# A change to a kernel

A Trainium2 kernel in Tile. Each change is traced through the code before it is run; then its result is given, and at the end why.

## The inputs

From the reference program:

~~~python
D_MODEL = 1024
BATCH = 1
SEQ = 512
DEPTH = 1
N_META = 16
ATTN_HEADS = 4
ATTN_HEAD_DIM = 64
ATTN_VALUE_DIM = 2 * ATTN_HEAD_DIM
ATTN_WIDTH = ATTN_HEADS * ATTN_VALUE_DIM
CONV_WIDTH = D_MODEL - ATTN_WIDTH
CONV_K = 3
MIX_WIDTH = ATTN_WIDTH + CONV_WIDTH
IN_PROJ_WIDTH = 3 * ATTN_WIDTH + 3 * CONV_WIDTH
N_EXPERTS = 16
EC_CAPACITY_FACTOR = 2
D_FF_EXPERT = 2 * D_MODEL
ROPE_THETA = 10000.0
Q_BLOCK = 128
NORM_EPS = 1e-6
DEPTH_2 = 2
CHUNK = 64
N_MEM = 256
N_A_LAYERS = DEPTH_2 // 2
N_B_LAYERS = DEPTH_2 - N_A_LAYERS
EPS = 1e-6
M_HEADS = 4
M_HEAD_DIM = D_MODEL // M_HEADS
M_WIDTH = M_HEADS * M_HEAD_DIM
CONV_W = 4
B_HEADS = 8
QK_NOPE = 128
QK_ROPE = 64
QK_HEAD = QK_NOPE + QK_ROPE
V_HEAD = 128
B_WIDTH = B_HEADS * V_HEAD
Q_LORA = 384
KV_LORA = 256
MEM_HEADS = 4
MEM_HEAD_DIM = 128
MEM_WIDTH = MEM_HEADS * MEM_HEAD_DIM
A_IN = 2 * M_WIDTH + 3 * M_WIDTH + 2 * M_HEADS + 2 * MEM_WIDTH
B_IN = Q_LORA + B_WIDTH + 2 * MEM_WIDTH
A_MIX = M_WIDTH + MEM_WIDTH
def setup_inputs(seed=0):
    out = dict(first_inputs(seed))
    for name, value in second_inputs(seed + 1).items():
        if name != "x":
            out[name + "_2"] = value
    return out
def setup_inputs(seed=0):
    import zlib
    import numpy as np
    out = dict(_drawn_inputs(seed))
    spreads = {}
    factors = {'lambda_q1': 8.0,
     'attn_subln_g': 4.578,
     'ffn_norm_g': 4.658,
     'a_norm_2': 6.581,
     'a_conv_b_2': 64.0,
     'a_ig_bias_2': 200.0,
     'a_h_norm_2': 8.0,
     'b_norm_2': 8.0,
     'b_q_lat_norm_2': 8.0,
     'b_q_gain_2': 8.0,
     'kv_norm_2': 8.0,
     'kv_lat_norm_2': 8.0,
     'k_gain_2': 8.0,
     'mem_norm_2': 8.0,
     'mem_q_gain_2': 8.0,
     'mem_k_gain_2': 8.0}
    for name, (base, spread) in spreads.items():
        noise = np.random.default_rng([zlib.crc32(name.encode()), seed]).standard_normal(out[name].shape)
        drawn = base * np.exp(spread * noise) if base else spread * noise
        out[name] = __import__('jax').numpy.asarray(drawn.astype(out[name].dtype))
    for name, factor in factors.items():
        out[name] = (out[name] * factor).astype(out[name].dtype)
    return out
~~~

## The kernel

This version passes the check below. Parts that the changes do not touch are left out, as marked.

~~~python
import math
from contextlib import ExitStack, nullcontext
import numpy as np
import concourse.bass as bass
import concourse.tile as tile
from concourse import mybir
F32 = mybir.dt.float32
F32R = mybir.dt.float32r
BF16 = mybir.dt.bfloat16
I32 = mybir.dt.int32
AF = mybir.ActivationFunctionType
OP = mybir.AluOpType
# ... lines 13 to 23 left out
def consts():
    p = np.arange(128)
    out = {}
    out["c_ident"] = np.eye(128, dtype=np.float32)
    inv = (10000.0 ** (-np.arange(0, 64, 2, dtype=np.float64) / 64)).astype(np.float32)
    ang = (np.arange(L, dtype=np.float32)[None, :] * inv[p % 32][:, None]).astype(np.float32)
    sgn = np.where((p // 32) % 2 == 0, -1.0, 1.0).astype(np.float32)[:, None]
    out["c_rope"] = np.stack([np.cos(ang), np.sin(ang) * sgn], 1).astype(np.float32)
    pos = np.zeros((128, 2, 5), np.float32)
    for t, (m, c0) in enumerate(XT):
        n = c0 + np.arange(m)
        pos[:m, 0, t], pos[:m, 1, t] = n // 16 * 16, n % 16
    slot = np.broadcast_to(np.arange(1, CAP + 1, dtype=np.float32), (128, CAP))
# ... lines 37 to 43 stand in the diff
    out["c_iota"] = np.arange(128, dtype=np.float32)[None, :]
    out["c_misc"] = np.concatenate([pos.reshape(128, 10), slot], 1).astype(np.float32)
    return out
class Kern:
    def __init__(self, ctx, tc, A, dbg):
        self.ctx, self.tc, self.A, self.dbg = ctx, tc, A, dbg
        self.nc = tc.nc
        nc = self.nc
        self.n = 0
        self.cst = ctx.enter_context(tc.tile_pool(name="cst", bufs=1))
# ... lines 54 to 63 left out
    def load_vecs(self, pool):
# ... lines 65 to 74 left out
        for n, src in srcs.items():
            if src is None:
                continue
            k = src.shape[0] * src.shape[1] // 128
            nc.gpsimd.dma_start(rows[r:r + k], src.rearrange("a (c p) -> (a c) p", p=128))
# ... lines 80 to 82 left out
    def vecs(self, ps):
        pt = self.t(ps, [128, 512], F32, "T", 2)
        self.nc.tensor.transpose(pt[:, :128], self.vrows, self.ident)
# ... lines 86 to 93 left out
    def t(self, pool, shape, dt=F32, name=None, bufs=None):
        self.n += 1
        kw = {} if bufs is None else {"bufs": bufs}
        return pool.tile(shape, dt, name=name or f"t{self.n}", **kw)
    def stream(self, items):
        self.queue += items
    def w_dma(self):
# ... lines 101 to 103 left out
        src, shape, pool, bufs, gain = self.queue[i][:5]
        width, tag = 2048, "raw"
        if isinstance(pool, str):
            if ":" in pool:
                (pool, tag), width = pool.split(":"), 4 * L
# ... lines 109 to 120 left out
        self.nc.sync.dma_start(v, src)
        self.raws[i] = v
        return True
    def w_cv(self):
# ... lines 125 to 131 left out
        v = self.raws.pop(i)
# ... lines 133 to 137 left out
        for r in (slice(0, c), slice(c, a)):
# ... lines 139 to 143 left out
            with self.tc.issue_after(self.hold.ins) if self.hold is not None else nullcontext():
# ... lines 145 to 147 left out
                else:
                    for k in range(n):
                        self.split(hv[:, k], lv[:, k], v[:, r.start + k], gain[:, r.start + k:r.start + k + 1])
# ... lines 151 to 154 left out
    def w_get(self, ahead_cv=1, ahead_dma=4):
# ... lines 156 to 159 left out
        r = self.cvs.pop(i)
# ... lines 161 to 167 left out
    def split(self, h, l, src, gain=None):
        nc = self.nc
        if gain is None:
            nc.scalar.activation(h, src, AF.Copy)
            return nc.vector.tensor_sub(l, src, h.bitcast(F32))
        else:
            nc.scalar.activation(h, src, AF.Copy, scale=gain)
            return nc.vector.scalar_tensor_tensor(l, src, gain, h.bitcast(F32), op0=OP.mult, op1=OP.subtract)
    def mm(self, out, l, r, st, sp):
        self.last_mm = self.nc.tensor.matmul(out, l, r, start=st, stop=sp)
        if self.pin:
            self.tc.keep_in_program_order(self.last_mm)
    def tp(self, out, src, ident):
        i = self.nc.tensor.transpose(out, src, ident)
        if self.pin:
            self.tc.keep_in_program_order(i)
    def acc(self, out, terms):
        n = len(terms)
        for i, (l, r) in enumerate(terms):
            self.mm(out, l, r, i == 0, i == n - 1)
    def rsqrt(self, pool, v, name):
# ... lines 189 to 193 left out
        nc.vector.tensor_scalar(y.bitcast(I32), y.bitcast(I32), -1.0, float(0x5f3759df), op0=OP.mult, op1=OP.add)
        nc.vector.tensor_scalar_mul(v, v, -0.5)
        for _ in range(3):
            nc.vector.tensor_mul(t, y, y)
            nc.vector.tensor_mul(t, t, v)
            nc.vector.scalar_tensor_tensor(y, t, 1.5, y, op0=OP.add, op1=OP.mult)
        return y
    def rstd(self, pool, ms, n, name):
        p, k = ms.shape
        v = self.t(pool, [128, k], F32, name + "v", 2)[:p]
        self.nc.vector.tensor_scalar(v, ms, 1.0 / n, EPS, op0=OP.mult, op1=OP.add)
        return self.rsqrt(pool, v, name)
    def rsqrt_s(self, pool, v, name):
# ... lines 207 to 213 left out
        nc.vector.scalar_tensor_tensor(y, t, 1.5, y, op0=OP.add, op1=OP.mult)
        return y
    def rstd_a(self, pool, ms, n, name):
# ... lines 217 to 219 left out
        nc.scalar.activation(y, ms, AF.Ln, scale=1.0 / n, bias=self.eps[:p])
        nc.vector.tensor_scalar(v, ms, 1.0 / n, EPS, op0=OP.mult, op1=OP.add)
        nc.scalar.activation(y, y, AF.Exp, scale=-0.5)
        nc.vector.tensor_mul(t, y, y)
        nc.vector.scalar_tensor_tensor(t, t, -0.5, v, op0=OP.mult, op1=OP.mult)
        nc.vector.scalar_tensor_tensor(y, t, 1.5, y, op0=OP.add, op1=OP.mult)
        return y
class Halves:
    def __init__(self, t, n=4):
        self.t, self.n = t, n
    def __getitem__(self, ix):
        c, n = ix[1], self.n
        if isinstance(c, slice):
            h = c.start // n
            c = slice(c.start - n * h, c.stop - n * h)
# ... lines 235 to 237 left out
def chain(*gs_):
    for g in gs_:
        yield from g
# ... lines 241 to 254 left out
def block1(K):
# ... lines 256 to 258 left out
    ident = K.t(cst, [128, 128], F32, "ident")
    nc.scalar.dma_start(ident, A["c_ident"])
    K.ident = ident
    K.eps = K.t(cst, [128, 1], F32, "eps")
# ... lines 263 to 272 left out
    ps = ps_b1.__enter__()
# ... lines 274 to 284 left out
    nc.sync.dma_start(g_bc, A["mix_norm_g"].to_broadcast([128, D]))
# ... lines 286 to 295 left out
    def values(pair, w, t):
        m, c0 = XT[t]
        o = K.t(ps, [128, 512], F32, "P", 2)
        s = slice(pair * 256, pair * 256 + 256)
        if m < 128:
# ... lines 301 to 304 left out
            K.split(v_sb[0][:m, t, s], v_sb[1][:m, t, s], y)
            return
        K.acc(o[:m, :256], [(hT[a][:, k, c0:c0 + m], w[b][:, k, :]) for k in range(8) for a, b in TRIPLES])
        K.split(v_sb[0][:m, t, s], v_sb[1][:m, t, s], o[:m, :256])
# ... lines 309 to 311 left out
    for t in (0, 1, 4, 2, 3):
# ... lines 313 to 319 left out
        for hf in range(2):
            pt = K.t(ps, [128, 4, 128], F32, "T", 2)
            for c in range(4):
                cc = 4 * hf + c
                nc.tensor.transpose(pt[:, c, :m], hn[:m, cc * 128:(cc + 1) * 128], ident[:m, :m])
            cs = slice(4 * hf, 4 * hf + 4)
            K.split(hT[0][:, cs, c0:c0 + m], hT[1][:, cs, c0:c0 + m], pt[:, :, :m])
# ... lines 327 to 337 left out
    HALF = [slice(0, 264), slice(264, 528)]
# ... lines 339 to 347 left out
    def gen_qk(pair, which):
        w = K.w_get()
        for j in range(2):
            raw = K.t(p, [128, L], F32, "qraw", 2)
            sw = K.t(p, [128, L], F32, "sw", 2)
            t1 = K.t(p, [128, L], F32, "t1")
            def put(cs, o):
                nc.scalar.activation(raw[:, cs], o, AF.Copy)
                nc.vector.tensor_mul(t1[:, cs], raw[:, cs], rope[:, 0, cs])
            yield from proj_T(w, j, put)
            for b in range(4):
                nc.sync.dma_start(sw[32 * b:32 * b + 32], raw[32 * (b ^ 1):32 * (b ^ 1) + 32])
            nc.gpsimd.tensor_tensor(sw, sw, rope[:, 1], op=OP.mult)
            nc.vector.tensor_add(t1, t1, sw)
            if (which, 2 * pair + j) not in qk:
                qk[which, 2 * pair + j] = [K.t(p, [128, L], F32R, f"{which}{i}", 3) for i in range(2)]
            hl = qk[which, 2 * pair + j]
            K.split(hl[0], hl[1], t1, 0.125 if which == "q" else None)
    def gen_v(pair):
        w = K.w_get()
        for t in (0, 4, 1, 2, 3):
            values(pair, w, t)
            yield 2600
    def gen_conv(pair):
        ccs, us = [], []
        w = K.w_get()
        for j in range(2):
            c = K.t(p, [128, L], F32, "cc", 2)
            yield from proj_T(w, j, lambda cs, o: nc.scalar.activation(c[:, cs], o, AF.Copy))
            ccs.append(c)
        w = K.w_get()
        for j in range(2):
# ... lines 380 to 383 left out
            yield from proj_T(w, j, lambda cs, o: nc.vector.tensor_mul(u[:, cs.start + 1:cs.stop + 1], o, cv[:, cs]))
            wj = K.v("cw").rearrange("p (j c) -> p c j", j=3)[:, 2 * pair + j]
            nc.scalar.activation(cv, u[:, 0:L], AF.Copy, scale=wj[:, 0:1])
            nc.vector.scalar_tensor_tensor(cv, u[:, 1:L + 1], wj[:, 1:2], cv, op0=OP.mult, op1=OP.add)
            nc.vector.scalar_tensor_tensor(cv, u[:, 2:L + 2], wj[:, 2:3], cv, op0=OP.mult, op1=OP.add)
        w = K.w_get()
        for j in range(2):
            yield from proj_T(w, j, lambda cs, o: nc.vector.tensor_mul(mixed[:, 4 + 2 * pair + j, cs], o,
                                                                       ccs[j][:, cs]))
    def gen_attn(h):
# ... lines 394 to 397 left out
        def trans(a, t):
            m, c0 = XT[t]
            pt = K.t(ps, [128, 4, 128], F32, "T", 2)
            for kt in range(4):
                nc.tensor.transpose(pt[:, kt, :m], a[:m, XT[kt][1]:XT[kt][1] + 128], ident[:m, :m])
            K.split(aT[0][:, :, c0:c0 + m], aT[1][:, :, c0:c0 + m], pt[:, :, :m])
            if t == 4:
                pt = K.t(ps, [128, 4, 128], F32, "T", 2)
                nc.tensor.transpose(pt[:16, 0, :16], a[:16, 0:16], ident[:16, :16])
                K.split(aM[0][:, 0:16], aM[1][:, 0:16], pt[:16, 0, :16])
        pend = None
        for t in (4, 0, 1, 2, 3):
# ... lines 410 to 413 left out
            for i in range(2):
                r = slice(64 * i, 64 * i + 64)
                s = K.t(ps, [128, 2, 512], F32, "S", 2)
# ... lines 417 to 420 left out
                nc.scalar.activation(v2(e[:m]), s[:m, :, :264], AF.Exp, bias=mx[:m, i:i + 1], accum_out=sm[:m, i:i + 1])
# ... lines 422 to 427 left out
            nc.vector.scalar_tensor_tensor(es[0][:m], es[1][:m], rs[:m, 1:2], es[0][:m], op0=OP.mult, op1=OP.add)
# ... lines 429 to 437 left out
        for t in range(4):
            nc.tensor.transpose(pt[:16, t], am[:, t], ident)
        K.split(aM[0][:, 16:L], aM[1][:, 16:L], pt[:16].rearrange("p a b -> p (a b)"))
        yield 900
        o = K.t(ps, [128, 2, 512], F32, "S", 2)
        hs = slice(h * 128, h * 128 + 128)
# ... lines 444 to 454 left out
        for cs in HALF:
            s = K.t(ps, [128, 512], F32, "P", 2)[:, :264]
            K.mm(s, onesd, sq[:, cs], True, True)
            nc.scalar.activation(y[:, cs], s, AF.Ln, bias=K.eps)
            nc.vector.tensor_scalar_add(sq[:, cs], s, EPS)
        nc.scalar.activation(y, y, AF.Exp, scale=-0.5)
# ... lines 461 to 464 left out
        nc.vector.scalar_tensor_tensor(y, t, -3.0, y, op0=OP.add, op1=OP.mult)
        nc.vector.tensor_mul(mixed[:, h], mixed[:, h], y)
        yield 900
    run_gen(chain(gen_qk(0, "q"), gen_qk(0, "k")))
    lamv = K.t(p, [128, 4, 64], F32, "lamv")
    for i, n in enumerate(("lambda_q1", "lambda_q2", "lambda_k1", "lambda_k2")):
        nc.gpsimd.dma_start(lamv[:, i], A[n].to_broadcast([128, 64]))
# ... lines 472 to 487 left out
    K.p_pa = pa_b1
    route(K, mixed, pa)
def route(K, mixed, pa):
    nc, tc, A, ident = K.nc, K.tc, K.A, K.ident
    K.p_pm = tc.tile_pool(name="pm", bufs=1, side="right", reuse_waits="tile")
    K.pm = K.p_pm.__enter__()
    K.p_x1 = tc.tile_pool(name="ex1", bufs=1, side="right", reuse_waits="tile")
    K.pools["ex1"] = K.p_x1.__enter__()
    K.n0 = len(K.queue)
# ... lines 497 to 502 left out
    ps = ps_rt.__enter__()
    K.hn_d = nc.dram_tensor("hn_d", [L, D], F32, kind="Internal").ap()
    K.xs = [K.t(K.pm, [128, D], F32, f"x{t}") for t in range(4)]
# ... lines 506 to 509 left out
    K.iota = K.t(K.pm, [CAP, 128], F32, "iota")
# ... lines 511 to 595 left out
    K.mr_d = nc.dram_tensor("mr_d", [2, 128, 2, 512], F32, kind="Internal").ap()
    K.mk_d = nc.dram_tensor("mk_d", [2, 128, 4, 256], F32, kind="Internal").ap()
    K.mv_d = nc.dram_tensor("mv_d", [2, 128, 2, 512], F32, kind="Internal").ap()
# ... lines 599 to 608 left out
        K.hold = hi if n == 0 else None
        w = K.w_get()
        K.hold = None
# ... lines 612 to 630 left out
    K.p_pe = tc.tile_pool(name="ex", bufs=1, reuse_waits="tile")
# ... lines 632 to 639 left out
    src = affT
    nfull = (CAP - 1) // 8
    for _ in range(nfull):
        nc.vector.max(m8, src)
        nc.vector.match_replace(cur, m8, src, -1.0)
        src = cur
# ... lines 646 to 664 left out
        K.hold = nc.vector.tensor_tensor(oh[:m], misc[:m, 10:10 + CAP][:, None, :].to_broadcast([m, NE, CAP]),
                                sl[:m, t][:, :, None].to_broadcast([m, NE, CAP]), op=OP.is_equal)
# ... lines 667 to 681 left out
    xo = K.t(ps, [128, 512], F32, "R")
    xo = xo[:, :NE * 6].rearrange("p (e f) -> p e f", f=6)
    for e in range(NE):
        K.mm(xo[:CAP, e], xd[:, e], identr[:, 6 * e:6 * e + 6], True, True)
    K.idx = K.t(K.pm, [CAP, NE], I32, "idx")
    K.gate = K.t(K.pm, [CAP, NE], F32, "gate")
# ... lines 688 to 691 left out
    K.fi = K.t(K.pm, [CAP, 4, NE], F32, "fi")
    K.first = gather(K, 0)
    K.n_first = (K.n0 + K.n1, K.n0 + K.n1 + 2)
    nc.vector.tensor_add(K.gate, xs[:, :, 3], xs[:, :, 4])
    nc.vector.tensor_add(K.gate, K.gate, xs[:, :, 2])
    for t in range(4):
        nc.vector.tensor_scalar(K.fi[:, t], xs[:, :, 0], -float(NM + 128 * t), None, op0=OP.add)
# ... lines 699 to 703 left out
    mkv = [K.t(pc, [128, 2, 512], F32, n) for n in ("mk", "mv")]
    for j in range(4):
        hold, K.hold = K.hold, None if j < 2 else K.hold
        w = K.w_get(1 if j < 3 else 0, K.ring)
        K.hold = hold
        for t in range(2):
# ... lines 710 to 712 left out
            nc.scalar.activation(mkv[j // 2][:, t, j % 2 * 256:j % 2 * 256 + 256], o[:, :256], AF.Copy)
    for x, d in zip(mkv, (K.mr_d, K.mv_d)):
# ... lines 715 to 718 left out
def mem_load(K, gain, mt):
    K.nc.sync.dma_start(gain, K.A["mem_norm_2"][None, :].to_broadcast([128, D]))
    for t in range(2):
        K.nc.sync.dma_start(mt[t], K.A["mem_2"][0, 128 * t:128 * t + 128])
def mem_norm(K, p, gain, mt, ms, junk=None):
    junk = junk or K.t(p, [128, D], BF16, "junk")
    K.nc.scalar.activation(junk, mt, AF.Square, accum_out=ms)
    r = K.rstd(p, ms[:, :], D, "rs")
    K.nc.scalar.activation(mt, mt, AF.Copy, scale=r)
    K.nc.gpsimd.tensor_tensor(mt, mt, gain, op=OP.mult)
def mem_keys(K, p, l, mks):
    nc, A = K.nc, K.A
    gk = K.t(p, [128, 2, 128], F32, "mkg")
    nc.sync.dma_start(gk[:, 0], A["mem_k_gain_2"][l:l + 1].to_broadcast([128, 128]))
    nc.sync.dma_start(gk[:, 1], A["mem_q_gain_2"][l:l + 1].to_broadcast([128, 128]))
# ... lines 734 to 743 left out
    nc.gpsimd.tensor_tensor(mk, mk, r[:, :, None].to_broadcast([128, 8, 128]), op=OP.mult)
    nc.gpsimd.tensor_tensor(mk, mk, gk[:, 0:1].to_broadcast([128, 8, 128]), op=OP.mult)
    yield 0
def mem_keysT(K, p, ps, l, mk):
    nc = K.nc
    for t in range(2):
        mkT = K.t(p, [128, 4, 128], F32, "m_raw", 2)
        pt = K.t(ps, [128, 4, 128], F32, "T", 2)
        for i in range(4):
            nc.tensor.transpose(pt[:, i], mk[:, 4 * t + i], K.ident)
# ... lines 754 to 756 left out
def expert_items(K):
    A = K.A
    mkv = A["mem_w_kv_2"].rearrange("l (c p) n -> l p c n", p=128)
    mem = lambda l: [(mkv[l][:, :, 256 * j:256 * (j + 1)], (8, 256)) for j in range(4)]
# ... lines 761 to 774 left out
    K.ring = len(slots)
# ... lines 776 to 790 left out
def gather(K, e, xg=None):
    if e < K.ne:
        K.xg = K.t(K.pools["ex"], [CAP, D], F32, "xg") if xg is None else xg
        return K.nc.gpsimd.indirect_dma_start(out=K.xg, out_offset=None, in_=K.hn_d,
                                       in_offset=bass.IndirectOffsetOnAxis(ap=K.idx[:, e:e + 1], axis=0))
def experts(K):
    nc, tc, A, ident = K.nc, K.tc, K.A, K.ident
    ps_ex = tc.tile_pool(name="exps", bufs=1, space=PSUM, reuse_waits="tile")
    ps = ps_ex.__enter__()
# ... lines 800 to 804 left out
    def rows_66(src, dst):
        T = K.t(ps, [128, 2, 512], F32, "T")
        for c in range(8):
            K.tp(T[:, c // 4, (c % 4) * CAP:(c % 4 + 1) * CAP],
                                src[:, c * 128:(c + 1) * 128], ident[:CAP, :CAP])
        return K.split(dst[0], dst[1], T[:, :, :4 * CAP].rearrange("p a (c s) -> p a c s", s=CAP))
# ... lines 811 to 814 left out
    def gemm(o, x, kk, w, first, last):
        for c in range(2):
            k = kk + c
            for i, (a, b) in enumerate(TRIPLES):
                for n in range(2):
                    K.mm(o[:CAP, n], x(a, k), w[b][:, c, n * 512:(n + 1) * 512],
# ... lines 821 to 823 left out
    def sums(y, e, tags, after):
# ... lines 825 to 828 left out
        nc.vector.tensor_tensor(oh, K.iota[:, None, :].to_broadcast([CAP, 4, 128]),
                                K.fi[:, :, e:e + 1].to_broadcast([CAP, 4, 128]), op=OP.is_equal)
# ... lines 831 to 844 left out
    def mem_T(t):
        o = K.t(ps, [128, 2, 512], F32, "T")
        for c in range(8):
            K.tp(o[:, c // 4, c % 4 * 128:c % 4 * 128 + 128], K.mt[t][:, c * 128:c * 128 + 128], ident)
        if t == 0:
            K.memT = [K.t(K.pools["apre"], [128, 8, 256], F32R, f"memT{i}") for i in range(2)]
        K.split(*(x[:, :, 128 * t:128 * t + 128] for x in K.memT), o.rearrange("p a (c s) -> p (a c) s", s=128))
    xT = {}
    K.pin = True
    K.hold = gather_T(0)
    gather(K, 1)
    left = iter(())
    for e in range(K.ne):
        x = xT.pop(e)
# ... lines 859 to 901 left out
    K.pin = False
# ... lines 903 to 908 left out
        K.hold = K.last_y
# ... lines 910 to 919 left out
        K.hold = None
# ... lines 921 to 937 left out
def rows_T(K, ps, dst, src, cols):
    nc = K.nc
    for hf in range(2):
        pt = K.t(ps, [128, 4, 128], F32, "T", 2)
        for c in range(4):
            nc.tensor.transpose(pt[:, c], src[:, (4 * hf + c) * 128:(4 * hf + c + 1) * 128], K.ident)
        K.split(dst[0][:, 4 * hf:4 * hf + 4, cols], dst[1][:, 4 * hf:4 * hf + 4, cols], pt)
def mem_q(K, p, ps, w, hT, dst):
    nc, ident = K.nc, K.ident
# ... lines 947 to 949 left out
    for t in range(4):
        ts = slice(128 * t, 128 * t + 128)
# ... lines 952 to 958 left out
    nc.vector.tensor_scalar(v, ms, 128 * EPS, None, op0=OP.add)
    r = K.rsqrt(p, v, "m_rs").rearrange("p (t j) -> p t j", j=2)
    nc.vector.tensor_mul(q, q, r[:, :, :, None].to_broadcast([128, 4, 2, 128]))
    yield 0
    for j in range(2):
        o = K.t(ps, [128, 4, 128], F32, "T", 2)
        for t in range(4):
            nc.tensor.transpose(o[:, t], q[:, t, j], ident)
        d = dst(j)
        K.split(d[0], d[1], o)
# ... lines 969 to 973 left out
def mem_fetch(K, p, l, h, bufs=1, raw=("m_raw", 1)):
# ... lines 975 to 979 left out
    K.split(kv[0], kv[1], raw)
    return kv
def mem_attn(K, p, ps, kv, qT, dst, tp="m_pT"):
# ... lines 983 to 985 left out
    pT = [K.t(p, [128, 2, 512], F32R, f"{tp}{i}") for i in range(2)]
    for g in range(2):
        s = K.t(ps, [128, 2, 256], F32, "S", 2)
# ... lines 989 to 993 left out
        for t in range(2):
            nc.scalar.activation(e[:, t], s[:, t], AF.Exp, bias=st[:, 0, t:t + 1], accum_out=st[:, 1, t:t + 1])
        nc.vector.reciprocal(st[:, 2], st[:, 1])
        pt = K.t(ps, [128, 2, 2, 128], F32, "T", 2)
        for t in range(2):
            nc.scalar.activation(e[:, t], e[:, t], AF.Copy, scale=st[:, 2, t:t + 1])
            for c in range(2):
                nc.tensor.transpose(pt[:, c, t], e[:, t, 128 * c:128 * c + 128], K.ident)
        cols = slice(256 * g, 256 * g + 256)
        K.split(pT[0][:, :, cols], pT[1][:, :, cols], pt.rearrange("p c t s -> p c (t s)"))
        yield 1120
    o = K.t(ps, [128, 512], F32, "O", 1)
    K.acc(o, [(mvh[a][:, c], pT[b][:, c]) for c in range(2) for a, b in TRIPLES])
    nc.vector.scalar_tensor_tensor(dst, o, 0.5, dst, op0=OP.mult, op1=OP.mult)
    yield 1300
def silu2(K, p, dst, src):
    th = K.t(p, [128, 512], F32, "e", 3)
    K.nc.scalar.activation(th, src, AF.Tanh, scale=0.5)
    K.nc.vector.scalar_tensor_tensor(dst, th, 1.0, src, op0=OP.add, op1=OP.mult)
def softmax_T(K, p, ps, s, scale, nb):
# ... lines 1014 to 1022 left out
    nc.scalar.activation(e[:, :n], s, AF.Exp, bias=st[:, 1:2], scale=scale, accum_out=st[:, 2:3])
# ... lines 1024 to 1026 left out
    for c in range(nb):
        nc.tensor.transpose(pt[:, c], e[:, 128 * c:128 * c + 128], K.ident)
# ... lines 1029 to 1032 left out
def mm_part(K, acc, hT, k0, w, nk, first, last):
    for t in range(4):
        ts = slice(128 * t, 128 * t + 128)
        for k in range(nk):
            for i, (a, b) in enumerate(TRIPLES):
                K.mm(acc[t], hT[a][:, k0 + k, ts], w[b][:, k], first and k == 0 and i == 0,
# ... lines 1039 to 1041 left out
def out_proj(K, ps, mixed, his, rest, final):
    order = ORDER
    mh = [{}, {}]
    for c, hi in zip(order, his):
        mh[0][c], mh[1][c] = hi, rest(c)
        K.split(hi, mh[1][c], mixed(c))
    for n in range(4):
        acc = acc4(K, ps, 256)
        w = [K.w_get(0), K.w_get()]
        def part(t, cs):
            for c in cs:
                for i, (a, b) in enumerate(TRIPLES):
                    K.mm(acc[t], mh[a][c][:, 128 * t:128 * t + 128], w[c // 8][b][:, c % 8],
# ... lines 1055 to 1065 left out
def out_items(K, w):
    for n in range(4):
        ns = slice(256 * n, 256 * n + 256)
# ... lines 1069 to 1086 left out
def a_pre(K):
    nc, A, ident = K.nc, K.A, K.ident
    K.p_pre = K.tc.tile_pool(name="apre", bufs=1, side="right", reuse_waits="tile")
    p = K.pools["apre"] = K.p_pre.__enter__()
    K.ms = []
    K.gbc = K.t(p, [128, 2, D], F32, "gbc")
    nc.gpsimd.dma_start(K.gbc[:, 0], A["final_norm_g"][None, :].to_broadcast([128, D]))
    nc.gpsimd.dma_start(K.gbc[:, 1], A["a_norm_2"].to_broadcast([128, D]))
    K.gb = K.t(p, [4, 2], F32, "gb")
    nc.gpsimd.dma_start(K.gb[:, 0:1], A["a_ig_bias_2"].rearrange("a h -> h a"))
    nc.gpsimd.dma_start(K.gb[:, 1:2], A["a_fg_bias_2"].rearrange("a h -> h a"))
    w8, cs2 = K.src = K.t(p, [128, 8, 8], F32, "w8"), K.t(p, [128, 132], F32, "cs2")
    nc.gpsimd.dma_start(w8, A["a_w_in_2"][0].rearrange("(c p) n -> p c n", p=128)[:, :, 5120:5128])
    nc.gpsimd.dma_start(cs2, A["c_mask"])
    if K.fuse:
        K.mt = [K.t(p, [128, D], F32, f"mt{t}") for t in range(2)]
        K.gm = K.t(p, [128, D], F32, "gm")
        mem_load(K, K.gm, K.mt)
def a_pre2(K):
    nc, p, ident = K.nc, K.pools["apre"], K.ident
    w8, cs2 = K.src
    wif = K.t(p, [128, 8, 36], F32, "wif")
    nc.gpsimd.memset(wif, 0.0)
    nc.gpsimd.tensor_copy(wif[:, :, 0:4], w8[:, :, 0:4])
# ... lines 1111 to 1120 stand in the diff
def a_squares(K, t):
    nc, x, p = K.nc, K.xs[t], K.pools["apre"]
    K.ms.append(K.t(p, [128, 2], F32, f"ms{t}"))
    junk = K.t(p, [128, D], BF16, "junk")
    nc.scalar.activation(junk, x, AF.Square, accum_out=K.ms[t][:, 0:1])
    nc.vector.tensor_mul(x, x, K.gbc[:, 0])
    junk = K.t(p, [128, D], BF16, "junk")
    nc.scalar.activation(junk, x, AF.Square, accum_out=K.ms[t][:, 1:2])
def block2_a(K):
    nc, tc, A, ident = K.nc, K.tc, K.A, K.ident
    K.x_d = nc.dram_tensor("x_d", [4, 128, D], F32, kind="Internal").ap()
# ... lines 1132 to 1138 left out
    ps = ps_.__enter__()
# ... lines 1140 to 1142 left out
    p1 = pa_.enter_context(tc.tile_pool(name="a1", bufs=1, reuse_waits="tile"))
    hT = [K.t(p1, [128, 8, 512], F32R, f"hT{i}") for i in range(2)]
    pt_ = tc.tile_pool(name="at", bufs=1, reuse_waits="tile")
    p = pt_.__enter__()
    def values(v, w, t):
        ts = slice(128 * t, 128 * t + 128)
        o = K.t(ps, [128, 512], F32, "P", 3)
        K.acc(o[:, :256], [(hT[a][:, k, ts], w[b_][:, k]) for k in range(8) for a, b_ in TRIPLES])
        K.split(v[0][:, t, :256], v[1][:, t, :256], o[:, :256])
# ... lines 1152 to 1166 left out
    for t in range(4):
# ... lines 1168 to 1172 left out
        nc.vector.tensor_scalar(v[:, 0:1], ms[:, 0:1], 1.0 / D, EPS, op0=OP.mult, op1=OP.add)
        nc.vector.tensor_scalar(v[:, 1:2], ms[:, 1:2], 1.0 / D, None, op0=OP.mult)
        nc.vector.scalar_tensor_tensor(v[:, 1:2], v[:, 0:1], EPS, v[:, 1:2], op0=OP.mult, op1=OP.add)
# ... lines 1176 to 1178 left out
        rows_T(K, ps, hT, hn, slice(128 * t, 128 * t + 128))
        if K.fuse and t == 0:
            fill(w0, 0, 1)
        w = w or K.w_get()
        if K.fuse and t in (1, 2):
            w1 = K.w_get(0) if t == 1 else w1
            fill(w1, 1, t - 1)
        values(v0, w, t)
    for t in range(4):
        nc.gpsimd.tensor_scalar(K.xs[t], K.xs[t], rs[t][:, 0:1], None, op0=OP.mult)
        nc.sync.dma_start(K.x_d[t], K.xs[t])
    if K.fuse:
        nc.gpsimd.dma_start(K.mv_d[1], mv)
# ... lines 1192 to 1200 stand in the diff
    ig, f, t1, t2, lf = row("ig"), row("fg"), row("t1"), row("t2"), row("lf")
    nc.vector.tensor_scalar(ig, o[0:4], K.gb[:, 0:1], None, op0=OP.add)
    nc.vector.tensor_scalar(f, o[32:36], K.gb[:, 1:2], None, op0=OP.add)
    nc.vector.tensor_scalar_mul(t1, f, -1.0)
    nc.vector.tensor_tensor(t1, t1, f, op=OP.min)
    nc.scalar.activation(t1, t1, AF.Exp)
    nc.scalar.activation(t1, t1, AF.Ln, bias=1.0)
    nc.vector.scalar_tensor_tensor(lf, f, 0.0, t1, op0=OP.min, op1=OP.subtract)
    m, b = row("m"), row("b")
    nc.vector.tensor_tensor_scan(m, lf, ig, 0.0, op0=OP.add, op1=OP.max)
    nc.gpsimd.memset(t2, 1.0)
    for t in range(4):
        ts = slice(128 * t, 128 * t + 128)
        nc.vector.tensor_tensor_scan(b[:, ts], t2[:, ts], lf[:, ts], 0.0, op0=OP.mult, op1=OP.add)
# ... lines 1215 to 1218 left out
    for S in range(4):
        for T in range(S + 1, 4):
            e = b[:, 128 * T - 1:128 * T]
            if T == S + 1:
                nc.vector.tensor_copy(tot[:, S, T:T + 1], e)
            else:
                nc.vector.tensor_add(tot[:, S, T:T + 1], tot[:, S, T - 1:T], e)
    RR = K.t(p, [128, 512], F32, "RR")
    nc.gpsimd.memset(RR, 0.0)
    for S in range(4):
        d = slice(32 * S, 32 * S + 4)
        nc.vector.tensor_copy(RR[d, 128 * S:128 * S + 128], bm[:, 128 * S:128 * S + 128])
# ... lines 1231 to 1238 stand in the diff
        nc.tensor.transpose(o[:, 8 * t:8 * t + 4], ig[:, ts], ident[:4, :4])
        nc.tensor.transpose(o[:, 8 * t + 4:8 * t + 8], m[:, ts], ident[:4, :4])
    cb = K.t(p1, [128, 4, 8], F32, "cb")
    nc.vector.tensor_copy(cb, o[:, :32].rearrange("p (t x) -> p t x", x=8))
    em = K.t(p1, [128, 4, 4], F32, "em")
    nc.scalar.activation(em, cb[:, :, 4:8], AF.Exp, scale=-1.0)
    pt_.__exit__(None, None, None)
    K.p_pre.__exit__(None, None, None)
    K.p_pm.__exit__(None, None, None)
    p = pa_.enter_context(tc.tile_pool(name="a2", bufs=1, reuse_waits="tile"))
    K.p_pq = tc.tile_pool(name="aq", bufs=1, side="right", reuse_waits="tile")
    pq = K.p_pq.__enter__()
    offs = [0, 512, 896, 1152]
    qkv = {("v", 0): v0}
    def gen_v(h):
        w = K.w_get()
        v = new_v()
        for t in range(4):
            values(v, w, t)
            yield 2600
        qkv["v", h] = v
    def gen_qk(h, which):
        w = K.w_get()
        d = [K.t(pq, [128, 2, 512], F32R, f"{'qk'[which]}{i}") for i in range(2)]
        for j in range(2):
            o = proj512(K, ps, w, hT, j)
            u = K.t(p, [128, 515], F32, "u", 2)
            nc.gpsimd.memset(u[:, 0:3], 0.0)
            nc.scalar.activation(u[:, 3:515], o, AF.Copy)
            ch = which * 8 + 2 * h + j
            cw = acw[:, ch]
            cv = K.t(p, [128, 512], F32, "cv", 2)
            nc.scalar.activation(cv, u[:, 0:512], AF.Identity, scale=cw[:, 0:1], bias=acb[:, ch:ch + 1])
            for x_ in range(1, 4):
                nc.vector.scalar_tensor_tensor(cv, u[:, x_:x_ + 512], cw[:, x_:x_ + 1], cv, op0=OP.mult, op1=OP.add)
            silu2(K, p, cv, cv)
            K.split(d[0][:, j], d[1][:, j], cv)
            yield 5200
        qkv["qk"[which], h] = d
    def gen_zo(h):
        w = K.w_get()
        for j in range(2):
            silu2(K, p, mixed[2 * h + j], proj512(K, ps, w, hT, j))
            yield 5200
        w = K.w_get()
        for j in range(2):
            o = proj512(K, ps, w, hT, j)
            th = K.t(p, [128, 512], F32, "e", 3)
            nc.scalar.activation(th, o, AF.Tanh, scale=0.5)
            mx = mixed[2 * h + j]
            nc.vector.scalar_tensor_tensor(mx, th, 1.0, mx, op0=OP.add, op1=OP.mult)
            yield 5200
# ... lines 1291 to 1311 stand in the diff
        st = K.t(p, [128, 4, 3], F32, "st4")
        sq = K.t(p, [128, 256], BF16, "sq")
        for T in range(4):
            o = K.t(ps, [128, 512], F32, "O", 1)
            K.acc(o[:, :258], [(pT[a][:, offs[S] + 128 * (T - S):offs[S] + 128 * (T - S) + 128], v[b_][:, S])
                               for S in range(T + 1) for a, b_ in TRIPLES])
            x = st[:, T]
            nc.vector.tensor_scalar_mul(x[:, 0:1], o[:, 256:257], -1.0)
            nc.vector.tensor_tensor(x[:, 0:1], x[:, 0:1], o[:, 256:257], op=OP.max)
            nc.vector.tensor_tensor(x[:, 0:1], x[:, 0:1], em[:, T, h:h + 1], op=OP.max)
# ... lines 1322 to 1328 left out
            nc.vector.tensor_scalar_mul(ht[:, T], ht[:, T], r[:, T:T + 1])
        hts[h] = ht
        yield 0
    def gen_gate(h):
        ht = hts[h]
        for j in range(2):
            pt = K.t(ps, [128, 4, 128], F32, "T", 2)
            for T in range(4):
                nc.tensor.transpose(pt[:, T], ht[:, T, 128 * j:128 * j + 128], ident)
            mx = mixed[2 * h + j]
# ... lines 1339 to 1345 stand in the diff
            mq[2 * i + j] = [K.t(p, [128, 4, 128], F32R, f"mqT{x}", 2) for x in range(2)]
            return mq[2 * i + j]
        yield from mem_q(K, p, ps, w, hT, dst)
        w = K.w_get()
        for j in range(2):
            silu2(K, p, mixed[8 + 2 * i + j], proj512(K, ps, w, hT, j))
            yield 5200
    def gen_mem(h):
        if h % 2 == 0:
# ... lines 1355 to 1361 stand in the diff
    interleave((chain(gen_gate(0), mem_keys(K, p, 0, mks)), 1800), (gen_p(1), 31000))
    interleave((chain(mem_keysT(K, p, ps, 0, mks[0]), gen_attn(1)), 13000), (gen_zo(1), 21000))
    interleave((gen_gate(1), 900), (gen_memproj(0), 21000))
    interleave((chain(gen_mem(0), gen_mem(1)), 8000), (gen_p(2), 31000))
    interleave((gen_attn(2), 13000), (gen_zo(2), 21000))
    interleave((chain(gen_gate(2), mem_keys(K, p, 1, mks)), 1800), (gen_p(3), 31000))
    interleave((chain(mem_keysT(K, p, ps, 1, mks[1]), gen_attn(3)), 13000), (gen_memproj(1), 21000))
    interleave((chain(gen_mem(2), gen_gate(3), gen_mem(3)), 8800), (gen_zo(3), 24000))
    his = []
    for x in ("q0", "q1", "k0", "k1", "v0", "v1"):
# ... lines 1372 to 1376 left out
    K.px_ = tc.tile_pool(name="xres", bufs=1, reuse_waits="tile", side="right")
    K.x = x = K.t(K.px_.__enter__(), [128, 4, D], F32, "x")
# ... lines 1379 to 1383 left out
    def final(t, n, acc):
        ns = slice(256 * n, 256 * n + 256)
# ... lines 1386 to 1392 left out
def block2_b(K, out):
    nc, tc, A, ident = K.nc, K.tc, K.A, K.ident
# ... lines 1395 to 1401 left out
    ps = pl("bps", space=PSUM)
# ... lines 1403 to 1434 left out
    def mq_(i):
        keys.append(("mq", i))
# ... lines 1437 to 1452 left out
    def get(*key):
        assert keys.pop() == key, key
# ... lines 1455 to 1459 left out
    nc.scalar.dma_start(gpe[:, 0], A["b_q_gain_2"][:, 128:192].to_broadcast([128, 64]))
# ... lines 1461 to 1472 left out
    nc.scalar.dma_start(gpk[:, 0], A["k_gain_2"][None, 128:192].to_broadcast([128, 64]))
    for t in range(4):
# ... lines 1475 to 1479 left out
        rows_T(K, ps, hT, hn, slice(128 * t, 128 * t + 128))
# ... lines 1481 to 1486 left out
    nc.gpsimd.tensor_copy(maskr[:, 1], ident)
# ... lines 1488 to 1492 left out
    nc.vector.tensor_mul(ang, pf[:, :, None].to_broadcast([128, 4, 32]), cs[:, None, 0:32].to_broadcast([128, 4, 32]))
    nc.vector.tensor_scalar_mul(kk, ang, float(np.float32(1 / (2 * math.pi))))
# ... lines 1495 to 1497 left out
    for bits in (8, 11, None):
# ... lines 1499 to 1502 left out
        nc.vector.scalar_tensor_tensor(ang, kk, -c, ang, op0=OP.mult, op1=OP.add)
# ... lines 1504 to 1508 left out
    nc.vector.tensor_scalar(kk, kk, -1.0, math.pi / 2, op0=OP.mult, op1=OP.add)
    nc.scalar.activation(trig[:, 0], kk, AF.Sin)
    def rope_rows(pool, dst, src, heads):
        sh = [128, 4, heads, 32]
        cos = trig[:, 0][:, :, None, :].to_broadcast(sh)
        sin = trig[:, 1][:, :, None, :].to_broadcast(sh)
        x1, x2 = src[:, :, :, 0:32], src[:, :, :, 32:64]
        d1, d2 = dst[:, :, :, 0:32], dst[:, :, :, 32:64]
        for d, a, b, op in ((d1, cos, sin, OP.subtract), (d2, sin, cos, OP.add)):
# ... lines 1518 to 1522 left out
    nc.scalar.dma_start(lg[:, 0:256], A["kv_lat_norm_2"][None, :].to_broadcast([128, 256]))
    nc.scalar.dma_start(lg[:, 256:640], A["b_q_lat_norm_2"].to_broadcast([128, 384]))
# ... lines 1525 to 1537 left out
    def latent_T(raw, n, dst):
        for c in range(n // 128):
            o = K.t(ps, [128, 4, 128], F32, "T", 2)
            for t in range(4):
                nc.tensor.transpose(o[:, t], raw[:, t, 128 * c:128 * c + 128], ident)
            K.split(dst[0][:, c], dst[1][:, c], o.rearrange("p t s -> p (t s)"))
# ... lines 1544 to 1556 left out
    nc.gpsimd.tensor_tensor(kr, kr, gpk.to_broadcast([128, 4, 64]), op=OP.mult)
# ... lines 1558 to 1562 left out
    qkv, mq = {}, {}
    def gen_q(pr):
# ... lines 1565 to 1568 left out
        for t in range(4):
            ts = slice(128 * t, 128 * t + 128)
# ... lines 1571 to 1580 left out
        nc.gpsimd.tensor_tensor(qg, qg, gpe[:, 0][:, None, None, :].to_broadcast([128, 4, 2, 64]), op=OP.mult)
# ... lines 1582 to 1585 left out
    def gen_kv(pr):
# ... lines 1587 to 1592 left out
        for t in range(4):
            ts = slice(128 * t, 128 * t + 128)
# ... lines 1595 to 1599 left out
            K.split(v[0][:, t], v[1][:, t], o[:, :, 1])
            yield 1300
        nc.vector.tensor_add(ms, ms, pss[:, :, None].to_broadcast([128, 4, 2]))
        rk = K.rstd(p, ms.rearrange("p t x -> p (t x)"), 192, "rsk").rearrange("p (t x) -> p t x", x=2)
        kp = K.t(p, [128, 4, 2, 64], F32, "m_raw")
        nc.gpsimd.tensor_tensor(kp, kpe[:, :, None, :].to_broadcast([128, 4, 2, 64]),
                                rk[:, :, :, None].to_broadcast([128, 4, 2, 64]), op=OP.mult)
        nc.vector.tensor_mul(ks, ks, rk[:, :, :, None].to_broadcast([128, 4, 2, 128]))
        qkv["kv", pr] = ks, kp, v
        yield 0
    def gen_T(pr):
        qs, qp, rq = qkv["q", pr]
        ks, kp, v = qkv["kv", pr]
        def tr(src, name, gain):
            o = K.t(ps, [128, 4, 128], F32, "T", 2)
            for t in range(4):
                nc.tensor.transpose(o[:, t], src(t), ident)
            d = [K.t(pq, [128, 512], F32R, f"{name}{i}") for i in range(2)]
            K.split(d[0], d[1], o.rearrange("p t s -> p (t s)"), gain)
# ... lines 1619 to 1625 left out
    def gen_attn(pr):
        qT, kT, qpT, kpT, v, rq = qkv[pr]
        for hh in range(2):
            pT = [K.t(p, [128, 13, 128], F32R, f"pT{i}") for i in range(2)]
            hs = slice(64 * hh, 64 * hh + 64)
            for t in range(4):
                n = 128 * (t + 1)
                ts = slice(128 * t, n)
                s = K.t(ps, [128, 512], F32, "S", 2)
                terms = [(qT[hh][a][:, ts], kT[hh][b][:, :n]) for a, b in TRIPLES]
                terms += [(qpT[a][hs, ts], kpT[b][hs, :n]) for a, b in TRIPLES]
                for i, (l, r_) in enumerate(terms):
                    K.mm(s[:, :n], l, r_, i == 0, False)
                K.mm(s[:, ts], maskr[:, 1], maskr[:, 0], False, True)
                pt = softmax_T(K, p, ps, s[:, :n], rq[:, t, hh:hh + 1], t + 1)
                K.split(*(x[:, t:t + 3 * t + 1:3] for x in pT), pt)
                yield 600 + 400 * t
            o = K.t(ps, [128, 512], F32, "O", 1)
            for c in range(4):
                for i, (a, b) in enumerate(TRIPLES):
                    K.mm(o[:, 128 * c:], v[a][:, c, hh], pT[b][:, 4 * c:3 * c + 4],
# ... lines 1647 to 1650 left out
    def gen_mq(i):
        w = get("mq", i)
        def dst(j):
            mq[2 * i + j] = [K.t(p, [128, 4, 128], F32R, f"mqT{x}", 2) for x in range(2)]
            return mq[2 * i + j]
        yield from mem_q(K, p, ps, w, hT, dst)
    def gen_mem(h):
        kv = mem_fetch(K, p, 1, h, 1, ("e", 3))
        yield from mem_attn(K, p, ps, kv, mq[h], mixed(8 + h), tp="pT")
# ... lines 1660 to 1662 left out
    S = lambda i: chain(gen_T(i), gen_attn(i))
    run_gen(chain(gen_q(0), gen_kv(0)))
    interleave((S(0), 8000), (chain(gen_mq(0), gen_kv(1), gen_q(1)), 22500))
    interleave((chain(S(1), gen_mem(0)), 15000), (chain(Z(1, A2), gen_kv(2), gen_q(2), MZ(0, A2)), 32000))
    interleave((chain(S(2), gen_mem(1)), 9000), (chain(Z(2, A2), gen_kv(3), gen_q(3)), 21600))
# ... lines 1668 to 1680 left out
    def part(t, cs, one=False):
        nonlocal prev
        for c in cs:
            for i, (a, b) in enumerate(TRIPLES):
                beg, end = c == 0 and i == 0, c == ORDER[-1] and i == 2
                with tc.issue_after(prev.ins) if (beg or end) and t % 2 and not one else nullcontext():
                    K.mm(acc[t], mh[a][c][:, 128 * t:128 * t + 128], wo_[c // 8][b][:, c % 8],
# ... lines 1688 to 1690 left out
    def final(t, n, k):
        ns = slice(256 * n, 256 * n + 256)
# ... lines 1693 to 1695 left out
    def gen_out():
# ... lines 1697 to 1702 left out
        for i, c in enumerate(ORDER[:8]):
            mh[0][c], mh[1][c] = hi[:, i], rest(c)
            K.split(mh[0][c], mh[1][c], mixed(c))
# ... lines 1706 to 1710 left out
    interleave((chain(S(3), gen_mem(2), gen_mem(3)), 16000), (chain(gen_mq(1), Z(3, A2), MZ(1, A2), gen_out()), 42500))
    his = iter([K.t(pq, [128, 512], F32R, f"{x}{i}") for x in ("qT0", "kT0") for i in range(2)])
    rests = vbuf()
    for c in ORDER[8:]:
        mh[0][c] = next(his)
        mh[1][c] = rest(c)
        K.split(mh[0][c], mh[1][c], mixed(c))
# ... lines 1718 to 1728 left out
def emit(tc, A, dbg=None, stages=("b1",), ne=NE):
    with ExitStack() as ctx:
        if MANUAL:
            ctx.enter_context(tc.manual_schedule())
        K = Kern(ctx, tc, A, dbg or {})
        K.ne = ne
        K.r1, K.r2 = 7, 2
        K.n1 = 19
        K.fuse = "a" in stages and "ex" in stages
# ... lines 1738 to 1746 left out
        if "test2" in stages:
            K.ident = K.t(K.cst, [128, 128], F32, "ident")
            tc.nc.scalar.dma_start(K.ident, A["c_ident"])
            with tc.tile_pool(name="vps", bufs=1, space=PSUM, reuse_waits="tile") as vps:
                with tc.tile_pool(name="vrp", bufs=1, reuse_waits="tile") as vrp:
# ... lines 1752 to 1779 left out
def kernel(**inputs):
    import concourse.bacc as _bacc
    from concourse.bass_utils import run_bass_kernel_spmd as _run
    nc = _bacc.Bacc("TRN2", target_bir_lowering=False, num_devices=1)
    arrays = {n: np.ascontiguousarray(inputs[n]) for n in _INS}
    arrays.update({n: np.ascontiguousarray(a) for n, a in consts().items()})
    A = {}
    for n, a in arrays.items():
        A[n] = nc.dram_tensor(n, a.shape, mybir.dt.from_np(a.dtype), kind="ExternalInput").ap()
    A["out"] = nc.dram_tensor("out_0_dram", (512, D), F32, kind="ExternalOutput").ap()
# ... lines 1790 to 1793 left out
~~~

## The check

Each version is built for the chip and then run in the instruction-level simulator with its race detector on. The run must end, and the outputs must be finite and agree with the reference within bounds. A version can fail by a data race, a semaphore race, a deadlock, NaN or inf, wrong values, a read of memory that it has not written, or a refusal by the build. The simulator fills memory that was never written with NaN and refuses most reads of bytes that still belong to an earlier tile. Tile gives a tile its slot at its first write; tiles of one tag take their slots in the order in which the code first writes them, while other ready work may be reordered; a deadlock over slots is found when the kernel is built.

## Change 1, to the kernel above

~~~diff
--- before.py
+++ after.py
@@ -37,7 +37,7 @@
     sel = np.zeros((128, 4), np.float32)
     for h in range(4):
         sel[h::32, h] = 1.0
-    ntri = np.where(p[None, :] > p[:, None], -1e30, 0.0).astype(np.float32)
+    ntri = np.where(p[:, None] > p[None, :], -1e30, 0.0).astype(np.float32)
     out["c_mask"] = np.concatenate([sel, ntri], 1)
     bm = np.where((p[:, None] < 64) & (p[None, :] >= 64), -1e30, 0.0)
     out["c_bmisc"] = np.concatenate([np.broadcast_to(inv, (128, 32)), bm], 1).astype(np.float32)
@@ -1111,10 +1111,6 @@
     nc.gpsimd.tensor_copy(wif[:, :, 32:36], w8[:, :, 4:8])
     K.wifs = [K.t(p, [128, 8, 36], F32R, f"wif{i}") for i in range(2)]
     K.split(K.wifs[0], K.wifs[1], wif)
-    K.cr = K.t(p, [128, 6, 128], F32R, "cr")
-    nc.gpsimd.tensor_copy(K.cr[:, 0:4], cs2[:, 0:4, None].to_broadcast([128, 4, 128]))
-    nc.gpsimd.tensor_copy(K.cr[:, 4], cs2[:, 4:132])
-    nc.gpsimd.tensor_copy(K.cr[:, 5], ident)
     if K.fuse:
         for t in range(2):
             mem_norm(K, p, K.gm, K.mt[t], K.t(p, [128, 1], F32, "mms", 2))
@@ -1192,9 +1188,8 @@
     hg = K.t(p1, [128, 8], F32, "hg")
     nc.vector.tensor_scalar_mul(hg, K.v("ahg"), 0.25)
     acw, acb = K.v("acw").rearrange("p (j c) -> p c j", j=4), K.v("acb")
-    cr = K.t(p1, [128, 6, 128], F32R, "cr")
-    nc.gpsimd.tensor_copy(cr, K.cr)
-    sel = cr[:, 0:4]
+    ntri = K.t(p1, [128, 128], F32, "ntri")
+    nc.gpsimd.tensor_copy(ntri, K.src[1][:, 4:132])
     o = K.t(ps, [128, 512], F32, "P", 3)
     K.acc(o[:36], [(K.wifs[a][:, k], hT[b][:, k]) for k in range(8) for a, b in TRIPLES])
     row = lambda name: K.t(p, [4, 512], F32, name)
@@ -1231,8 +1226,9 @@
         for T in range(S + 1, 4):
             ts = slice(128 * T, 128 * T + 128)
             nc.vector.tensor_scalar(RR[d, ts], bm[:, ts], tot[:, S, T:T + 1], None, op0=OP.add)
-    R2 = [K.t(p1, [128, 512], F32R, f"R{i}") for i in range(2)]
-    K.split(R2[0], R2[1], RR)
+    R_d = nc.dram_tensor("R_d", [4, 4, 512], F32, kind="Internal").ap()
+    for S in range(4):
+        nc.gpsimd.dma_start(R_d[S], RR[32 * S:32 * S + 4])
     o = K.t(ps, [128, 512], F32, "T", 2)
     for t in range(4):
         ts = slice(128 * t, 128 * t + 128)
@@ -1291,21 +1287,17 @@
     def gen_attn(h):
         q, k, v = (qkv[x, h] for x in "qkv")
         pT = [K.t(p, [128, 1280], F32R, f"pT{i}") for i in range(2)]
+        lw = lws.pop(h)
         for S in range(4):
             n = 512 - 128 * S
             ss = slice(128 * S, 128 * S + 128)
-            d = slice(32 * S, 32 * S + 4)
-            bc = K.t(ps, [128, 512], F32, "S", 2)
-            K.mm(bc[:, :n], sel[d, h], R2[0][d, 128 * S:], True, False)
-            K.mm(bc[:, :n], sel[d, h], R2[1][d, 128 * S:], False, False)
-            K.mm(bc[:, :128], cr[:, 4], cr[:, 5], False, True)
-            wt = K.t(p, [128, 512], F32, "e", 3)
-            nc.scalar.activation(wt[:, :n], bc[:, :n], AF.Exp, bias=cb[:, S, h:h + 1])
+            of = offs[S]
+            wt = lw[:, of:of + n]
+            nc.scalar.activation(wt, wt, AF.Exp, bias=cb[:, S, h:h + 1])
             s = K.t(ps, [128, 512], F32, "S", 2)
             K.acc(s[:, :n], [(k[a][:, j, ss], q[b_][:, j, 128 * S:]) for j in range(2) for a, b_ in TRIPLES])
-            nc.vector.scalar_tensor_tensor(wt[:, :n], s[:, :n], 1.0 / 64, wt[:, :n], op0=OP.mult, op1=OP.mult)
-            of = offs[S]
-            K.split(pT[0][:, of:of + n], pT[1][:, of:of + n], wt[:, :n])
+            nc.vector.scalar_tensor_tensor(wt, s[:, :n], 1.0 / 64, wt, op0=OP.mult, op1=OP.mult)
+            K.split(pT[0][:, of:of + n], pT[1][:, of:of + n], wt)
             yield 1600
         ht = K.t(p, [128, 4, 256], F32, "ht")
         ms = K.t(p, [128, 4], F32, "ms")
@@ -1339,7 +1331,13 @@
             nc.vector.scalar_tensor_tensor(mx, pt.rearrange("p t s -> p (t s)"), hg[:, 2 * h + j:2 * h + j + 1], mx,
                                            op0=OP.mult, op1=OP.mult)
             yield 440
-    mq, hts, mkv = {}, {}, {}
+    mq, hts, mkv, lws = {}, {}, {}, {}
+    def log_weights(h):
+        lw = lws[h] = K.t(p, [128, 1280], F32, "lw")
+        for S in range(4):
+            of, n = offs[S], 512 - 128 * S
+            nc.gpsimd.dma_start(lw[:, of:of + n], R_d[S, h:h + 1, 128 * S:].to_broadcast([128, n]))
+            nc.gpsimd.tensor_tensor(lw[:, of:of + 128], lw[:, of:of + 128], ntri, op=OP.add)
     def gen_memproj(i):
         w = K.w_get()
         def dst(j):
@@ -1355,7 +1353,10 @@
             for x in (h, h + 1):
                 mkv[x] = mem_fetch(K, p, 0, x, 2, ("m_raw", 2))
         yield from mem_attn(K, p, ps, mkv[h], mq[h], mixed[8 + h])
-    gen_p = lambda h: chain(gen_v(h), gen_qk(h, 1), gen_qk(h, 0))
+    def gen_p(h):
+        log_weights(h)
+        yield from chain(gen_v(h), gen_qk(h, 1), gen_qk(h, 0))
+    log_weights(0)
     run_gen(chain(gen_qk(0, 1), gen_qk(0, 0)))
     interleave((gen_attn(0), 13000), (gen_zo(0), 21000))
     mks = {}
~~~

### Trace

1. The diff, hunk by hunk.
- `consts`: `ntri` becomes -1e30 where row > column, in `c_mask` columns 4:132.
- `a_pre2`: `K.cr` ([128,6,128] F32R, pool apre) and its three copies go.
- `block2_a`, constants: `cr` and `sel` go from p1; `ntri` [128,128] F32 is copied from `K.src[1][:, 4:132]`.
- After RR: `R2` and its split go; DRAM `R_d` [4,4,512] gets four gpsimd DMAs.
- `gen_attn`: `bc` (PSUM tag "S"), three matmuls and `wt` (tag "e") go; `wt` is a slice of `lw`, worked in place.
- `log_weights`: tile `lw` [128,1280] F32, tag "lw", one slot; four broadcast DMAs and four gpsimd adds.
- `gen_p` becomes a generator that calls `log_weights(h)`; `log_weights(0)` is called up front.

2. Mask direction. The old term was `K.mm(bc[:, :128], cr[:, 4], cr[:, 5], False, True)`, stationary old ntri, moving identity. The Trainium skill's TensorE page says a matmul gives lhsT.T @ rhs, so the addend at [p,n] was old ntri[n,p], which is -1e30 where p > n. New ntri[p,n] is -1e30 where p > n and is added directly. Example p=5, n=3: old addend ntri[3,5] = -1e30, new ntri[5,3] = -1e30. At p=3, n=5 both are 0. The flip replaces the lost transposition exactly.

3. Row selection. `sel[h::32, h] = 1.0` with `sel[d, h]` and d = 32S..32S+3 picked partition 32S+h of RR. The new store is `R_d[S]` from `RR[32 * S:32 * S + 4]`, so R_d[S,h,:] is RR partition 32S+h. The read is `R_d[S, h:h + 1, 128 * S:]`. For S=0, h=0: partition 0, columns 0..511. For S=2, h=1: partition 65, columns 256..511. For S=3, h=3: partition 99, columns 384..511. These agree with the old `R2[..][d, 128 * S:]`. The fp32 value goes straight through, where before it was a sum of a high and a low part, so precision is not lost.

4. Are all bytes of R_d written before a read? RR has `memset(RR, 0.0)`, then for each S the block at columns 128S..128S+127, then for T > S the later blocks. The DMA copies all 512 columns of four rows; S=0..3 fills all of [4,4,512]. The stores stand in code before `log_weights(0)`.

5. Can the DRAM read overtake the DRAM write? Both are issued from gpsimd, and the Trainium skill's DMA page says two DMAs on one engine or queue are not ordered; only the completion semaphore orders them. So the wait has to come from Tile's dependency tracking on R_d. Tile records RAW, WAR and WAW from access history and generates every semaphore. The accesses are plain APs of one Internal DRAM tensor, with overlapping ranges that the history can match. The reader of R_d[S] gets a wait on the writer of R_d[S]. This closes through the tracking, not the queue.

6. Shapes and offsets of lw. offs = 0, 512, 896, 1152; n = 512, 384, 256, 128; ends = 512, 896, 1152, 1280. The slices tile the buffer exactly. The DMA source [1,n] is broadcast to [128,n]; a source may repeat, and each destination element is named once. The add covers `of:of + 128`, within every n, S=3 included. `gen_attn` reads `lw[:, of:of + n]`, all of it loaded. The gpsimd add has three SBUF operands in fp32; no PSUM is touched, so the engine may execute it.

7. Between the DMA into lw and the gpsimd add, and between the add and ScalarE's exp, does something wait? All three name overlapping parts of one tile, so Tile inserts RAW waits. The in-place exp is one ScalarE instruction at equal addresses. The following `scalar_tensor_tensor(wt, s[:, :n], 1.0 / 64, wt, ...)` has one PSUM tensor input and one SBUF input; at most one from PSUM is legal. `K.split` then reads `wt` on ScalarE and VectorE after that write.

8. Masked elements: finite + (-1e30) stays near -1e30, plus bias `cb` is still so, exp gives 0, and 0 times finite s is 0. No inf is added. Unmasked exponents are the same sum as before.

9. Slot of lw, one buffer. Order in code: `log_weights(0)`; gen_attn(0) pops it and finishes in its interleave; gen_p(1) writes lw for h=1; gen_attn(1) comes in the next interleave. gen_p(2) runs beside gen_mem(0), gen_mem(1), after gen_attn(1). gen_p(3) runs beside gen_gate(2), after gen_attn(2); gen_attn(3) follows. Every first write of the next lw follows the last read of the former one in code, and `lws.pop(h)` always finds its key. Could gpsimd, held at the h=1 DMA, block what gen_attn(0) needs? Its gpsimd-side inputs, such as lw(0) and the `u` memsets of gen_qk(0), come earlier in the queue. No cycle.

10. Names in scope. `lws` is assigned before `log_weights(0)`; the generator bodies run later. `p` inside `log_weights` is the variable of block2_a, already rebound to pool a2. A body with `yield from` makes `gen_p` lazy, so lw(1) is not allocated when gen_p(1) is merely built.

11. Does cs2 survive until its new late read? It is allocated once in apre, tag "cs2", filled by `nc.gpsimd.dma_start(cs2, A["c_mask"])`. The read in block2_a comes before `K.p_pre.__exit__`. `K.src` is set in `a_pre` and only unpacked in the printed `a_pre2`. The bytes are still its own.

12. RR lies in pool at, which closes before a2 opens over the same region. The R_d DMAs are accessors of RR, so its release, and any a2 tile laid over it (lw perhaps), waits for their completion. ntri is in p1, which stays open through gen_p(3).

13. Space. p1 loses 3072 + 4096 bytes and gains 512; a2 gains 5120. Net per partition in the head phase is 7168 - 5632 = 1536 bytes less. apre loses 3072. PSUM tag "S" keeps its two slots with fewer users; removing `bc` takes away its exp reader's wait, and s still has its own vector reader before reuse.

14. Leftover uses of `cr`, `sel`, `R2` or `K.cr` in the left-out parts cannot be checked; none is printed.

15. Weighing. Mask, index map, coverage, lifetime and space all close. The riskiest new access is the broadcast read of `R_d` after its store on the same gpsimd queue, closed by Tile's access history on that DRAM tensor with the store earlier in code. The forecast is that the version passes.

Verdict before the run: it passes the check (chance of passing: 88 in 100).

### Result

The version passed the check. It also gave the right result on a Trainium2 chip.

## Why change 1 passed

A near version produced NaN or inf:

~~~text
NonfiniteError: dt.float32@lw_15187_set:[[1280, 128], [1, 512]]_acted has 2455 nonfinite elements, 3.74603271484375%
~~~

From that version to this one:

~~~diff
--- before.py
+++ after.py
@@ -38,5 +38,5 @@
     for h in range(4):
         sel[h::32, h] = 1.0
-    ntri = np.where(p[None, :] > p[:, None], -1e30, 0.0).astype(np.float32)
+    ntri = np.where(p[:, None] > p[None, :], -1e30, 0.0).astype(np.float32)
     out["c_mask"] = np.concatenate([sel, ntri], 1)
     bm = np.where((p[:, None] < 64) & (p[None, :] >= 64), -1e30, 0.0)
~~~

The most fragile point is the direction of the causal mask. The old code added it with `K.mm(bc[:, :128], cr[:, 4], cr[:, 5], False, True)`. The Trainium skill's TensorE page gives `lhsT.T @ rhs`, so with the identity moving, that matmul transposed the table. The new `nc.gpsimd.tensor_tensor(lw[:, of:of + 128], lw[:, of:of + 128], ntri, op=OP.add)` adds it as stored. The flipped `ntri = np.where(p[:, None] > p[None, :], -1e30, 0.0)` supplies the missing transposition, and -1e30 again falls where row > column.

The near version differs only in that line. At row 5, column 3 it adds 0, so the exponent goes unmasked into `nc.scalar.activation(wt, wt, AF.Exp, bias=cb[:, S, h:h + 1])`. The message names an activated `lw` view with 128 rows of step 1280 and 512 columns, which is the S = 0 slice. Its 2455 nonfinite elements are 3.746% of 65536, and fewer than the 8128 places of one 128 by 128 block below the diagonal. Overflow of exp there is the likely source. It rests on exponents whose `bm` and `cb` preparation is partly left out. The correct mask turns those places into exp of about -1e30, which is 0.

The trace in hindsight. The forecast was right. Step 2 decided it: it derived the transposition from the matmul rule and checked 5, 3 and 3, 5 by hand. Step 8 followed the masked entries to 0. The recount holds: 3072 + 4096 = 7168 removed, 512 + 5120 = 5632 added, 1536 less, and offsets ending at 1280. Step 14 left unseen uses of removed names open, and the successful build and run settle that for executed code. The store and reload of `R_d` in step 5 rested on Tile's tracking of the DRAM tensor; the race detector and the correct chip run are consistent with it. The trace did not say what an unflipped mask would produce.

To carry over. When a mask that a matmul against the identity added is instead added elementwise, check one off-diagonal pair by hand, because that matmul transposes its stationary operand. If exp follows, an unmasked wrong side may overflow.
